# A change to a kernel

A Trainium2 kernel in Tile. Each change is traced through the code before it is run; then its result is given, and at the end why.

## The inputs

From the reference program:

~~~python
D_MODEL = 1024
BATCH = 1
SEQ = 512
DEPTH = 1
DEC_BATCH = 8
DEC_SEQ = 16
PAST_LEN = 1024
CHUNK = 64
N_MEM = 256
EPS = 1e-6
A_HEADS = 8
A_HEAD_DIM = 64
A_WIDTH = A_HEADS * A_HEAD_DIM
A_PAST_CHUNKS = 8
A_WINDOW = A_PAST_CHUNKS * CHUNK
A_BAND = A_WINDOW + CHUNK
A_MAX_REL = 128
A_N_REL = 2 * A_MAX_REL + 1
B_HEADS = 4
B_HEAD_DIM = 128
B_WIDTH = B_HEADS * B_HEAD_DIM
B_CONV = 4
C_HEADS = 16
C_HEAD_DIM = 64
C_INNER = C_HEADS * C_HEAD_DIM
C_GROUPS = 2
C_STATE = 128
C_XBC = C_INNER + 2 * C_GROUPS * C_STATE
C_CONV = 4
X_HEADS = 4
X_HEAD_DIM = D_MODEL // X_HEADS
D_FF = 2816
F_CONV = 3
IN_SPLITS = (3 * A_WIDTH, 3 * B_WIDTH, B_HEADS, B_HEADS, B_WIDTH, C_INNER, C_XBC, C_HEADS, 3 * D_MODEL)
N_IN = 3 * A_WIDTH + 3 * B_WIDTH + 2 * B_HEADS + B_WIDTH + C_INNER + C_XBC + C_HEADS + 3 * D_MODEL
kernel_name = 'hybrid_chunk_stream_encoder_step'
~~~

The reference program's inputs, by name, type and shape:

~~~text
x_prompt: float32 [1, 512, 1024]
x_sample: float32 [8, 16, 1024]
cache_attn_k: float32 [1, 8, 512, 8, 64]
cache_attn_v: float32 [1, 8, 512, 8, 64]
state_b_conv: float32 [1, 8, 3, 1536]
state_b_rec: float32 [1, 8, 4, 128, 128]
state_c_conv: float32 [1, 8, 3, 1536]
state_c_ssm: float32 [1, 8, 16, 64, 128]
state_ffn_conv: float32 [1, 8, 2, 2816]
cache_mem_k: float32 [1, 8, 256, 4, 256]
cache_mem_v: float32 [1, 8, 256, 4, 256]
mem_prompt: float32 [1, 256, 1024]
norm_mix: float32 [1, 1024]
w_in: float32 [1, 1024, 9240]
a_rel_bias: float32 [1, 257, 8]
b_conv_w: float32 [1, 4, 1536]
b_a_log: float32 [1, 4]
b_dt_bias: float32 [1, 4]
b_norm: float32 [1, 128]
c_conv_w: float32 [1, 4, 1536]
c_conv_b: float32 [1, 1536]
c_dt_bias: float32 [1, 16]
c_a_log: float32 [1, 16]
c_d: float32 [1, 16]
c_norm: float32 [1, 1024]
w_br_a: float32 [1, 512, 1024]
w_br_b: float32 [1, 512, 1024]
w_br_c: float32 [1, 1024, 1024]
w_out: float32 [1, 1024, 1024]
norm_x: float32 [1, 1024]
norm_mem: float32 [1, 1024]
wx_q: float32 [1, 1024, 1024]
wx_k: float32 [1, 1024, 1024]
wx_v: float32 [1, 1024, 1024]
wx_o: float32 [1, 1024, 1024]
norm_ffn: float32 [1, 1024]
w_up: float32 [1, 1024, 5632]
f_conv_w: float32 [1, 3, 2816]
f_conv_b: float32 [1, 2816]
w_down: float32 [1, 2816, 1024]
norm_final: float32 [1024]
~~~

## The kernel

This version passes the check below. Parts that the changes do not touch are left out, as marked.

~~~python
from contextlib import ExitStack
import concourse.bass as bass
import concourse.tile as tile
from concourse import mybir
from concourse.masks import make_identity
F32 = mybir.dt.float32
F32R = mybir.dt.float32r
I32 = mybir.dt.int32
AF = mybir.ActivationFunctionType
ALU = mybir.AluOpType
AX = mybir.AxisListType
PSUM = bass.MemoryType.PSUM
DRAM = bass.MemoryType.DRAM
P = 128
D = 1024
NK = 8
NT = 5
TOK = 640
HALF = 320
FF = 2816
NFF = 22
EPS = 1e-6
NEG = -3.0e38
FA, FS, FB, FC, FP, FX = 0.4, 0.8, 0.9, 1.5, 1.4, 0.75
NGA = 4
LS, LC, LX = 2, 2, 3
SKA = 2
MAGIC = float(0x5F3759DF)
NU = 38
NQ = 18
NW = 6
NS = 32
class Enc:
    def __init__(self, ctx, tc, I, O):
        self.tc, self.nc, self.I, self.O = tc, tc.nc, I, O
        e = ctx.enter_context
        self.cst = e(tc.tile_pool(name="cst", bufs=1))
        self.xp4 = e(tc.tile_pool(name="xp4", bufs=4))
        self.up = e(tc.tile_pool(name="up", bufs=NU))
        self.wp = e(tc.tile_pool(name="wp", bufs=NW))
        self.qp = e(tc.tile_pool(name="qp", bufs=NQ))
        self.xpp = e(tc.tile_pool(name="xpp", bufs=2))
        self.sm = e(tc.tile_pool(name="sm", bufs=NS))
        self.ps = e(tc.tile_pool(name="ps", bufs=2, space=PSUM))
        self.dr = e(tc.tile_pool(name="dr", bufs=1, space=DRAM))
        self.n = 0
        self.units, self.posts, self.done, self.credit = [], [], set(), 0.0
    def nm(self, s):
        self.n += 1
        return f"{s}{self.n}"
    def U(self, s, dt=F32, shape=(P, TOK)):
        return self.up.tile(list(shape), dt, name=self.nm(s), tag="U")
    def Q(self, s):
        return self.qp.tile([P, P], F32, name=self.nm(s), tag="Q")
    def SM(self, s, shape, dt=F32):
        return self.sm.tile(list(shape), dt, name=self.nm(s), tag="sm")
    def C(self, s, shape, dt=F32):
        return self.cst.tile(list(shape), dt, name=s, tag=s)
    def PD(self, s):
        return self.ps.tile([P, 2, 512], F32, name=self.nm(s), tag="D", bufs=2)
    def PP(self, s):
        return self.ps.tile([P, 512], F32, name=self.nm(s), tag="P", bufs=4)
    def add(self, name, gen, after=()):
        self.units.append((name, gen, set(after)))
    def tick(self):
        self.posts = [g for g in self.posts if next(g, self) is not self]
    def step(self):
        if not self.units or not self.units[0][2] <= self.done:
            return None
        name, gen, _ = self.units[0]
        for us in gen:
            return us
        while self.posts:
            self.tick()
        self.done.add(name)
        self.units.pop(0)
        return 0.0
    def pump(self, us):
        self.credit += us
        while self.credit > 0:
            c = self.step()
            if c is None:
                self.credit = 0.0
                break
            self.credit -= c
    def need(self, *names):
        for name in names:
            while name not in self.done:
                assert self.step() is not None, name
    def drive(self, gen, k=1.0):
        for us in gen:
            self.pump(us * k)
    def weave(self, *gens, lead=0):
        gens = list(gens)
        for _ in range(lead):
# ... lines 96 to 106 left out
    def fmj(self, wk, X, post, m=P, c=0, nm="fm", split=False):
        ps = self.PD(nm)
        wk = wk() if callable(wk) else wk
        n = len(wk)
        X = X() if callable(X) else X
# ... lines 112 to 122 left out
        if g is not None and next(g, self) is not self:
            self.posts.append(g)
    def tmj(self, wk, X, cb, tiles=range(NT), nm="tm", t0=0):
        wk = wk()
        n = len(wk)
        tiles = list(tiles)
        for i in range(0, len(tiles), 2):
            ps = self.PD(nm)
            pair = tiles[i:i + 2]
            for j, t in enumerate(pair):
                for k in range(n):
                    wh, wl = wk[k]
                    xh, xl = X[k]
                    s = slice((t - t0) * P, (t - t0 + 1) * P)
                    for p, (a, b) in enumerate(((xh, wh), (xl, wh), (xh, wl))):
                        self.mm(ps[:, j, :256], a[:, s], b,
                                start=(k == 0 and p == 0), stop=(k == n - 1 and p == 2))
                    if k % 2:
                        yield 0.64
            self.tick()
            cb(pair, ps)
    def load2(self, out, in_):
        self.nc.sync.dma_start(out, in_)
    def mm(self, out, lhsT, rhs, start=True, stop=True):
        self.nc.tensor.matmul(out, lhsT=lhsT, rhs=rhs, start=start, stop=stop)
    def tr(self, out, in_):
        b = in_.base_partition() if callable(in_.base_partition) else in_.base_partition
        k = in_.shape[0]
        self.nc.tensor.transpose(out, in_, self.ident[b:b + k, b:b + k])
    def tt(self, out, a, b, op, eng=None):
        (eng or self.nc.vector).tensor_tensor(out, a, b, op=op)
    def stt(self, out, a, s, b, op0, op1):
        self.nc.vector.scalar_tensor_tensor(out, a, s, b, op0=op0, op1=op1)
    def act(self, out, in_, f=AF.Copy, **kw):
        self.nc.scalar.activation(out, in_, f, **kw)
    def load(self, out, in_):
        self.nc.sync.dma_start(out, in_)
    def store(self, out, in_):
        self.nc.sync.dma_start(out, in_)
    def split(self, h, l, x, eng=None):
        self.act(h, x)
        self.tt(l, x, h.bitcast(F32), ALU.subtract, eng)
    def rsqrt(self, v_in, scale, eps, post=1.0):
        nc, n = self.nc, v_in.shape[1]
# ... lines 167 to 173 left out
        for _ in range(3):
# ... lines 175 to 180 left out
            return r
        return y
    def sumsq(self, x, acc):
        n = x.shape[1]
        junk = self.Q("junk") if n <= P else self.U("junk", shape=(P, n))
        self.act(junk[:, :n], x, AF.Square, accum_out=acc)
    def weights(self, w, c0, width, k0, nk):
        per = 1024 // P // (width // P) if width >= P else 8
        out = []
        for a in range(0, nk, per):
            n = min(per, nk - a)
            raw = self.wp.tile([P, per, width], F32, name=self.nm("raw"), tag="raw", bufs=2,
                               padded_shape=None)
            src = w[(k0 + a) * P:(k0 + a + n) * P, c0:c0 + width]
            self.load(raw[:, :n, :], src.rearrange("(k p) c -> p k c", p=P))
            out += self.split_w(raw, n, width)
        return out
    def split_w(self, raw, n, width):
        out = []
        half = max(1, raw.shape[1] // 2)
        for b in range(0, n, half):
            m = min(half, n - b)
            h = self.wp.tile([P, half, width], F32R, name=self.nm("wh"), tag="wh")
            l = self.wp.tile([P, half, width], F32R, name=self.nm("wl"), tag="wl")
            x = raw[:, b:b + m, :]
            self.act(h[:, :m, :], x)
            self.last_l = self.nc.gpsimd.tensor_tensor(l[:, :m, :], x, h[:, :m, :].bitcast(F32), op=ALU.subtract)
            out += [(h[:, i, :], l[:, i, :]) for i in range(m)]
        return out
    def setup(self):
        nc, I = self.nc, self.I
        def ones(name):
            t = self.C(name, [P, P])
            nc.gpsimd.memset(t, 1.0)
            return t
        def keep(t, pattern, base, cm, op=ALU.is_ge):
            v = t
            if len(pattern) == 2:
                v = t.rearrange("p (a b) -> p a b", b=pattern[1][1])
            nc.gpsimd.affine_select(out=v, in_=v, pattern=pattern, compare_op=op, fill=0.0,
                                    base=base, channel_multiplier=cm)
        self.one = ones("one")
        self.mi = ones("mi")
        keep(self.mi, [[1, P]], 0, -1)
        self.ms = ones("ms")
        keep(self.ms, [[-1, P]], -1, 1)
        def block(t, b):
            keep(t, [[-b, P // b], [0, b]], 0, 1)
            keep(t, [[b, P // b], [0, b]], b - 1, -1)
        self.blk = ones("blk")
        block(self.blk, 16)
        self.mi_s = self.C("mi_s", [P, P])
        self.ms_s = self.C("ms_s", [P, P])
        self.tt(self.mi_s, self.mi, self.blk, ALU.mult, nc.gpsimd)
        self.tt(self.ms_s, self.ms, self.blk, ALU.mult, nc.gpsimd)
        self.msr, self.ms_sr = self.C("msr", [P, P], F32R), self.C("ms_sr", [P, P], F32R)
        self.act(self.msr, self.ms)
        self.act(self.ms_sr, self.ms_s)
        self.lvl = []
        prev = self.ident
        for s in (1, 2, 4, 8, 16, 32, 64):
            cur = self.one
            if s < 64:
                cur = self.Q("cb")
                nc.gpsimd.memset(cur, 1.0)
                block(cur, 2 * s)
            m = self.C(f"lvl{s}", [P, P])
            self.tt(m, cur, prev, ALU.subtract, nc.gpsimd)
            self.tt(m, m, self.mi, ALU.mult, nc.gpsimd)
            self.lvl.append(m)
            prev = cur
        nc.gpsimd.tensor_scalar(self.lvl[0], self.lvl[0], -1.0, 1.0, op0=ALU.mult, op1=ALU.mult)
        self.blkc = self.C("blkc", [P, 8])
        nc.gpsimd.memset(self.blkc, 1.0)
        keep(self.blkc, [[-16, 8]], 0, 1)
        keep(self.blkc, [[16, 8]], 15, -1)
        self.par = self.C("par", [P, 2])
        v = self.blkc.rearrange("p (a c) -> p c a", c=2)
        nc.vector.tensor_reduce(self.par, v, axis=AX.X, op=ALU.add)
        va = self.Q("va")
        r = 0
        self.vcol = {}
        for name, ap in (("bcw", I["b_conv_w"][0].rearrange("i (f p) -> (i f) p", p=P)),
                         ("ccw", I["c_conv_w"][0].rearrange("i (f p) -> (i f) p", p=P)),
                         ("ccb", I["c_conv_b"].rearrange("o (f p) -> (o f) p", p=P)),
                         ("cn", I["c_norm"].rearrange("o (f p) -> (o f) p", p=P)),
                         ("bn", I["b_norm"])):
            n = ap.shape[0]
            self.load(va[r:r + n, :], ap)
            self.vcol[name] = (0, r)
            r += n
        vb = self.Q("vb")
        q = 0
        for name, ap in (("fcw", I["f_conv_w"][0].rearrange("i (f p) -> (i f) p", p=P)),
                         ("fcb", I["f_conv_b"].rearrange("o (f p) -> (o f) p", p=P))):
            n = ap.shape[0]
            self.load(vb[q:q + n, :], ap)
            self.vcol[name] = (1, q)
            q += n
        self.vec = []
        for j, (t, n) in enumerate(((va, r), (vb, q))):
            ps = self.PP("vps")
            self.tr(ps[:, :n], t[:n, :])
# ... lines 284 to 294 left out
    def vc(self, name, i):
        j, r = self.vcol[name]
        return self.vec[j][:, r + i:r + i + 1]
    def conv_states(self):
        I = self.I
        self.cstate = {}
        for key, name, nf, h in (("b", "state_b_conv", 12, 3), ("c", "state_c_conv", 12, 3),
                                 ("f", "state_ffn_conv", NFF, 2)):
            rows = 8 * h
            dst = self.C(f"st_{key}", [P, nf, rows])
            src = I[name][0].rearrange("b i c -> (b i) c")
            for f0 in range(0, nf, 4):
                n = min(4, nf - f0)
                t = self.U("cs", shape=(P, 512))
                self.load(t[:rows, :n * P], src[:, f0 * P:(f0 + n) * P])
                ps = self.PP("csp")
                for j in range(n):
                    self.tr(ps[:, j * rows:(j + 1) * rows], t[:rows, j * P:(j + 1) * P])
                self.act(dst[:, f0:f0 + n, :], ps[:, :n * rows].rearrange("p (a b) -> p a b", b=rows))
            self.cstate[key] = dst
    def rel_table(self):
        nc = self.nc
        self.relt = self.dr.tile([P, 8, 384], F32, name="relt")
        for i in range(8):
            t = self.U("rel", shape=(P, 384))
            self.load(t[:, 127:384], self.I["a_rel_rev"][i].partition_broadcast(P))
            nc.gpsimd.tensor_copy(t[:, 0:127], t[:, 127:128].broadcast_to([P, 127]))
            self.store(self.relt[:, i, :], t)
    def rel_ap(self, h, nq, c0, n):
        return bass.AP(tensor=self.relt.tensor, offset=self.relt.offset + h * 384 + 127 + c0,
                       ap=[[8 * 384 - 1, nq], [1, n]])
    def grow(self, g):
        out = []
        for j in range(2):
            t = self.U("grow", shape=(P, 512))
            self.load(t, g[j * 512:(j + 1) * 512].partition_broadcast(P))
            out.append(t)
        return out
    def XT(self, nm):
        t = [[self.xp4.tile([P, 4, TOK], F32R, name=self.nm(nm + a), tag="X", bufs=4) for _ in range(2)] for a in "hl"]
        return t, [(t[0][k // 4][:, k % 4, :], t[1][k // 4][:, k % 4, :]) for k in range(NK)]
    def token_norm(self, x, nm):
        nc = self.nc
# ... lines 338 to 350 left out
        for _ in range(3):
# ... lines 352 to 354 left out
    def norm_tile(self, x, g, nm):
        r = self.token_norm(x, nm)
        for j in range(2):
            xn = self.U("xn", shape=(P, 512))
            self.stt(xn, x[j][:, :512], r[:, 0:1], g[j], ALU.mult, ALU.mult)
            ps = self.PP("nps")
            for i in range(4):
                self.tr(ps[:, i * P:(i + 1) * P], xn[:, i * P:(i + 1) * P])
            yield j, ps.rearrange("p (a b) -> p a b", b=P)
    def norm_T(self, x, gain, nm, tiles=range(NT), to=None):
        g = gain
        (H, L), X = to or self.XT(nm)
        for t in tiles:
            s = slice(t * P, (t + 1) * P)
            for j, ps in self.norm_tile(x[t], g, nm):
                self.act(H[j][:, :, s], ps)
                self.tt(L[j][:, :, s], ps, H[j][:, :, s].bitcast(F32), ALU.subtract)
        return X
    def load_x(self, t):
        src = self.I["x_prompt"][0, t * P:(t + 1) * P] if t < 4 else \
            self.I["x_sample"].rearrange("b s d -> (b s) d")
        out = []
        for j in range(2):
            x = self.U("x", shape=(P, 512))
            self.load(x, src[:, j * 512:(j + 1) * 512])
            out.append(x)
        return out
    def conv(self, ps, key, f, hist, taps, bias, lt):
        nc = self.nc
        step = hist + 16
        base = hist + 512
        xp = self.xpp.tile([P, 688], F32, name=self.nm("xp"), tag="xp")
        nc.gpsimd.memset(xp[:, :hist], 0.0)
        smp = xp[:, base:base + 8 * step].rearrange("p (b c) -> p b c", c=step)
        nc.vector.tensor_copy(smp[:, :, :hist], self.cstate[key][:, f, :].rearrange("p (b c) -> p b c", c=hist))
        self.act(xp[:, hist:hist + HALF], ps[:, 0, :HALF])
        self.act(xp[:, hist + HALF:base], ps[:, 1, :192])
        self.act(smp[:, :, hist:], ps[:, 1, 192:HALF].rearrange("p (b c) -> p b c", c=16))
        t, i, nb = lt
        nc.gpsimd.tensor_copy(t[:, i * hist:(i + 1) * hist], xp[:, 512:512 + hist])
        nc.gpsimd.tensor_copy(
            t[:, (nb + 8 * i) * hist:(nb + 8 * i + 8) * hist].rearrange("p (b c) -> p b c", c=hist),
            xp[:, 512 + step:512 + 9 * step].rearrange("p (b c) -> p b c", c=step)[:, :, :hist])
        n = base + 8 * step - hist
        acc = self.xpp.tile([P, 688], F32, name=self.nm("xc"), tag="xc")
# ... lines 400 to 406 left out
    def silu_conv(self, ps, key, f, hist, taps, bias, lt, nm):
        ap, as_ = self.conv(ps, key, f, hist, taps, bias, lt)
        o = self.U(nm)
        os = o[:, 512:].rearrange("p (b c) -> p b c", c=16)
        self.act(o[:, :512], ap, AF.Tanh)
        self.act(os, as_, AF.Tanh)
        self.stt(o[:, :512], o[:, :512], 1.0, ap, ALU.add, ALU.mult)
        self.stt(os, os, 1.0, as_, ALU.add, ALU.mult)
        return o
    def store_conv(self, lt, cols, hist, op, os):
        t, _, nb = lt
        pt = self.PP("cst")
        self.tr(pt[:9 * hist * nb, :P], t[:, :9 * hist * nb])
        o = self.Q("cso")
        self.act(o[:9 * hist * nb, :], pt[:9 * hist * nb, :P])
        s = os[0].rearrange("b i c -> (b i) c")
        for i, c in enumerate(cols):
            self.store(op[0, 0, :, c:c + P], o[i * hist:(i + 1) * hist, :])
            self.store(s[:, c:c + P], o[(nb + 8 * i) * hist:(nb + 8 * i + 8) * hist, :])
    def decays(self, X):
        nc = self.nc
        w = self.I["w_in"][0]
        raw = self.wp.tile([P, 8, 24], F32, name="rawd", tag="raw", bufs=2)
        wv = w.rearrange("(k p) c -> p k c", p=P)
        self.load(raw[:, :, 0:8], wv[:, :, 3072:3080])
        self.load(raw[:, :, 8:24], wv[:, :, 6152:6168])
        h = self.wp.tile([P, 8, 24], F32R, name="rawdh", tag="wh")
        l = self.wp.tile([P, 8, 24], F32R, name="rawdl", tag="wl")
        self.split(h, l, raw, nc.vector)
        yield from self.fmj([(h[:, k, :], l[:, k, :]) for k in range(NK)], X, self.decays_post, m=24, nm="dps")
    def decays_post(self, ps):
# ... lines 438 to 495 left out
        self.dt = self.sp[:, :, 4:20]
    def tr5(self, src, cols=None):
        p1, p2 = self.PP("t5a"), self.PP("t5b")
        for t in range(4):
            self.tr(p1[:, t * P:(t + 1) * P], src(t))
        self.tr(p2[:, :P], src(4))
        return p1, p2
    def gdn_dense(self, h, X):
        nc = self.nc
        w = self.I["w_in"][0]
        bc3 = lambda ap, n: ap.unsqueeze(2).broadcast_to([P, n, P])
        r5 = lambda t: t.rearrange("p (a b) -> p a b", b=P)
        res = self.RB[h] = {}
        lt = self.Q("lt")
        def post(kind):
            f = kind * 4 + h
            def run(ps):
                c = self.silu_conv(ps, "b", f, 3, [self.vc("bcw", i * 12 + f) for i in range(4)], None,
                                   (lt, kind, 3), "bc")
                if kind < 2:
                    res["qk"[kind]] = c
                    if kind == 1:
                        res["kqs"] = self.U("kqs", shape=(P, 8, 2, 16))
                        res["ss"] = self.SM("bss", [P, 2 * NT])
                    nc.gpsimd.tensor_copy(res["kqs"][:, :, 1 - kind, :],
                                          c[:, 512:].rearrange("p (a b) -> p a b", b=16))
                yield
                ss = res["ss"]
                p1, p2 = self.tr5(lambda t: c[:, t * P:(t + 1) * P])
                if kind == 1:
                    o = res["kd"] = self.U("btm")
                    self.act(o[:, :512], p1)
                    self.act(o[:, 512:], p2[:, :P])
                if kind < 2:
                    for t in range(NT):
                        self.sumsq(p1[:, t * P:(t + 1) * P] if t < 4 else p2[:, :P],
                                   ss[:, kind * NT + t:kind * NT + t + 1])
                if kind == 0:
                    r = self.rsqrt(ss, 1.0, EPS)
                    sc = res["sc"] = self.SM("bsc", [P, 5, NT])
                    rq, rk = r[:, :NT], r[:, NT:]
                    self.stt(sc[:, 0, :], ss[:, NT:], EPS, rk, ALU.add, ALU.mult)
                    self.tt(sc[:, 1, :], rk, rk, ALU.mult)
                    self.tt(sc[:, 2, :], sc[:, 1, :], self.kdsc[:, :, h], ALU.mult)
                    self.tt(sc[:, 1, :], sc[:, 1, :], self.beta[:, :, h], ALU.mult)
                    nc.vector.tensor_single_scalar(sc[:, 3, :], rq, P ** -0.5, op=ALU.mult)
                    self.stt(sc[:, 4, :], rq, 1.0 / P ** 2, rq, ALU.mult, ALU.mult)
                if kind < 2:
                    return
                self.store_conv((lt, 0, 3), [j * 512 + h * P for j in range(3)], 3,
                                self.O["b_conv_prompt"], self.O["b_conv_sample"])
                sc = res["sc"]
                self.tt(r5(res["kd"]), r5(res["kd"]), bc3(sc[:, 2, :], NT), ALU.mult, nc.gpsimd)
                o = res["v"] = self.U("btm")
                self.tt(r5(o[:, :512]), r5(p1), bc3(sc[:, 0, 0:4], 4), ALU.mult)
                nc.vector.tensor_scalar(o[:, 512:], p2[:, :P], sc[:, 0, 4:5], None, op0=ALU.mult)
            return run
        def gate(ps):
            gs = self.U("gs")
            gv = gs.rearrange("p (a b) -> p a b", a=2)
            self.act(gv, ps[:, :, :HALF], AF.Tanh, scale=0.5)
            self.stt(gv, gv, 1.0, ps[:, :, :HALF], ALU.add, ALU.mult)
            res["gs"] = gs
        for kind in (1, 0, 2):
            f = kind * 4 + h
            yield from self.fmj(lambda: self.weights(w, 1536 + f * P, P, 0, NK), X, post(kind), nm="bps")
        yield from self.fmj(lambda: self.weights(w, 3080 + h * P, P, 0, NK), X, gate, nm="gps")
    def gdn_solve(self, h):
        nc = self.nc
        R = self.RB[h]
# ... lines 566 to 589 left out
        self.tt(ai[:, 512:], db[:, 512:], self.mi_s, ALU.mult, gp)
        def pair(lf, rf):
            p1, p2 = self.PP("pa"), self.PP("pb")
            for t in range(4):
                self.mm(t5(p1, t), lf(t), rf(t))
            self.mm(p2[:, :P], lf(4), rf(4))
            return p1, p2
# ... lines 597 to 606 left out
        L = self.U("L")
# ... lines 608 to 610 left out
        E = um
        self.tt(r5(E), r5(um), b5(self.lvl[0]), ALU.mult, gp)
        self.tt(r5(E), r5(E), b5(self.ident), ALU.add, gp)
        F = self.U("F")
        Y = self.U("Y")
# ... lines 616 to 642 left out
    def gdn_run(self, h):
        nc, I, O = self.nc, self.I, self.O
        gp = nc.vector
        r5 = lambda t: t.rearrange("p (a b) -> p a b", b=P)
        R = self.RB[h]
# ... lines 648 to 753 left out
    def ssd_pre(self, g, t):
        R = self.RC[g]
# ... lines 756 to 762 left out
        mi, ms = (self.mi_s, self.ms_sr) if smp else (self.mi, self.msr)
        gp = self.nc.gpsimd
        GME = (self.nc.vector, self.nc.gpsimd)
        S = R[t] = {}
# ... lines 767 to 795 left out
    def ssd_run(self, g, t):
        nc, O = self.nc, self.O
        gp = nc.vector
        R = self.RC[g]
# ... lines 800 to 806 left out
        py = self.PP("py")
# ... lines 808 to 841 left out
        nc, I, O = self.nc, self.I, self.O
# ... lines 843 to 856 left out
        src = I["state_c_ssm"][0, :, h0:h0 + 8].rearrange("b (i a) p n -> (a p) b i n", a=2)
# ... lines 858 to 895 left out
    def z_gate(self, g, X):
        w = self.I["w_in"][0]
        ys = self.ys[g]
        for q in range(2):
            def cb(pair, ps):
                n = len(pair)
                zt = self.U("zt", shape=(P, 2, 256))
                self.act(zt[:, :n, :], ps[:, :n, :256], AF.Tanh, scale=0.5)
                self.stt(zt[:, :n, :], zt[:, :n, :], 1.0, ps[:, :n, :256], ALU.add, ALU.mult)
                for j, t in enumerate(pair):
                    yv = ys[t][:, q * 256:(q + 1) * 256]
                    self.tt(yv, yv, zt[:, j, :], ALU.mult)
            yield from self.tmj(lambda: self.weights(w, 3592 + (2 * g + q) * 256, 256, 0, NK), X, cb)
    def c_norm(self, ys):
# ... lines 910 to 917 left out
        Y = []
# ... lines 919 to 935 left out
    def gates(self, X, gcol, tgs, mts):
        w = self.I["w_in"][0]
        for mt in mts:
            def run(ps):
                tg = tgs[mt] = self.U("tg")
                self.act(tg.rearrange("p (a b) -> p a b", a=2), ps[:, :, :HALF], AF.Tanh, scale=0.5)
            yield from self.fmj(lambda: self.weights(w, gcol + mt * P, P, 0, NK), X, run, nm="gps")
    def branch(self, X, Y, wbr, gcol, tgs, first):
        ahead = max(len(tgs), 1)
        yield from self.gates(X, gcol, tgs, range(len(tgs), ahead))
        Y = Y()
        nk = len(Y)
        for mt in range(NK):
            yield from self.gates(X, gcol, tgs, range(mt + ahead, min(mt + ahead + 1, NK)))
            def run(ps):
                tg = tgs.pop(mt)
                tv = tg.rearrange("p (a b) -> p a b", a=2)
                self.stt(tv, tv, 1.0, ps[:, :, :HALF], ALU.add, ALU.mult)
                if first:
                    self.m.append(tg)
                else:
                    self.tt(self.m[mt], self.m[mt], tg, ALU.add)
            if nk == 8:
                wk, c = (lambda: self.weights(wbr, mt * P, P, 0, 8)), 0
            else:
                if mt % 2 == 0:
                    pair = self.weights(wbr, mt * P, 256, 0, nk)
                wk, c = pair, (mt % 2) * P
            yield from self.fmj(wk, Y, run, c=c, nm="pps")
    def halves(self, ys):
        out = []
        for y in ys:
            h, l = self.U("yh", F32R), self.U("yl", F32R)
            self.split(h, l, y)
            out.append((h, l))
        return out
    def attn_v(self, X):
        w = self.I["w_in"][0]
        O = self.O
        V = self.V = [self.U("V", shape=(P, 512)) for _ in range(NT)]
        for c in range(2):
            def cb(pair, ps):
                for j, t in enumerate(pair):
                    self.act(V[t][:, c * 256:(c + 1) * 256], ps[:, j, :256])
            yield from self.tmj(lambda: self.weights(w, 1024 + c * 256, 256, 0, NK), X, cb)
        for t in range(4):
            self.store(O["attn_v_prompt"][0, 0].rearrange("s h d -> s (h d)")[t * P:(t + 1) * P], V[t])
        self.store(O["attn_v_sample"][0].rearrange("b s h d -> (b s) (h d)"), V[4])
    def attn_dense(self, p, X):
        nc, O = self.nc, self.O
        w = self.I["w_in"][0]
        qk = self.QK[p] = []
        if p == 0:
            self.qbd = [self.U("qbd", shape=(P, 2, 8, 32)) for _ in range(2)]
            for i in range(2):
                nc.gpsimd.memset(self.qbd[i], 0.0)
            self.ksm = self.U("ksm", shape=(P, 4, P))
        def post(j):
            def run(ps):
                t = self.U("aqk")
                self.act(t.rearrange("p (a b) -> p a b", a=2), ps[:, :, :HALF], scale=(0.125 if j == 0 else 1.0))
                qk.append(t)
                if j == 0:
                    for h in range(2):
                        nc.vector.tensor_copy(self.qbd[p // 2][64 * h:64 * h + 64, p % 2, :, 16 * h:16 * h + 16],
                                              t[64 * h:64 * h + 64, 512:].rearrange("p (a b) -> p a b", b=16))
                    return
                nc.vector.tensor_copy(self.ksm[:, p, :], t[:, 512:])
                yield
                p1, p2 = self.tr5(lambda i: t[:, i * P:(i + 1) * P])
                kt = self.U("ktm")
                self.act(kt[:, :512], p1)
                self.act(kt[:, 512:], p2[:, :P])
                dst = O["attn_k_prompt"][0, 0].rearrange("s h d -> s (h d)")[:, p * P:(p + 1) * P]
                self.store(dst.rearrange("(t p) c -> p t c", p=P), kt[:, :512].rearrange("p (t c) -> p t c", c=P))
                self.store(O["attn_k_sample"][0].rearrange("b s h d -> (b s) (h d)")[:, p * P:(p + 1) * P], kt[:, 512:])
            return run
        for j in range(2):
            yield from self.fmj(lambda: self.weights(w, j * 512 + p * P, P, 0, NK), X, post(j), nm="aps")
    def softmax(self, e, n, negm, mask=None):
        nc = self.nc
        ss = self.SM("esum", [P, 1])
        self.act(e, e, AF.Exp, bias=negm, accum_out=ss)
        rs = self.SM("ers", [P, 1])
        nc.vector.reciprocal(rs, ss)
        nc.vector.tensor_scalar(e, e, rs, None, op0=ALU.mult)
    def prompt_bias(self, p):
        nc = self.nc
        out = []
        for h in range(2):
            b = self.U("bias", shape=(P, 512))
            self.load(b[:, 256:], self.rel_ap(2 * p + h, P, 0, 256))
            nc.gpsimd.tensor_copy(b[:, 0:256], b[:, 256:257].broadcast_to([P, 256]))
            nc.vector.memset(b[0:64, 448:512], NEG)
            out.append(b)
        return out
    def attn_prompt(self):
        nc = self.nc
        V = self.V
# ... lines 1035 to 1083 left out
    def attn_sample(self):
        nc, I = self.nc, self.I
# ... lines 1086 to 1172 left out
        for b in range(8):
            yield from self.weave(*([scores(b + 1)] if b < 7 else []), out(b), lead=LS if b < 7 else 0)
    def add_proj(self, w, X, x, k0=0, nk=NK, nm="ap", tiles=range(NT), t0=0):
        for c in range(4):
            def cb(pair, ps):
                for j, t in enumerate(pair):
                    xv = x[t][c // 2][:, (c % 2) * 256:(c % 2) * 256 + 256]
                    self.tt(xv, xv, ps[:, j, :256], ALU.add)
            yield from self.tmj(lambda: self.weights(w, c * 256, 256, k0, nk), X, cb, tiles=tiles, nm=nm, t0=t0)
    def mem_norm(self):
        g = self.grow(self.I["norm_mem"][0])
        T = [[self.U("mT" + a, F32R, (P, 2, 256)) for _ in range(4)] for a in "hl"]
        for t in range(2):
            x = []
            for j in range(2):
                x.append(self.U("mx", shape=(P, 512)))
                self.load(x[j], self.I["mem_prompt"][0, t * P:(t + 1) * P, j * 512:(j + 1) * 512])
            s = slice(t * P, (t + 1) * P)
            for j, ps in self.norm_tile(x, g, "mem"):
                for i in range(2):
                    self.act(T[0][2 * j + i][:, :, s], ps[:, 2 * i:2 * i + 2, :])
                for i in range(2):
                    self.tt(T[1][2 * j + i][:, :, s], ps[:, 2 * i:2 * i + 2, :],
                            T[0][2 * j + i][:, :, s].bitcast(F32), ALU.subtract)
        self.MX = [(T[0][k // 2][:, k % 2, :], T[1][k // 2][:, k % 2, :]) for k in range(NK)]
    def mem_kv(self):
        I, O = self.I, self.O
        res = []
        for name, w in (("mem_k_prompt", I["wx_k"][0]), ("mem_v_prompt", I["wx_v"][0])):
            T = [[self.U("mkv", shape=(P, 512)) for _ in range(2)] for _ in range(2)]
            res.append(T)
            dst = O[name][0, 0].rearrange("s h d -> s (h d)")
            for c in range(4):
                def cb(pair, ps):
                    for j, t in enumerate(pair):
                        self.act(T[t][c // 2][:, (c % 2) * 256:(c % 2) * 256 + 256], ps[:, j, :256])
                        if c % 2:
                            self.store(dst[t * P:(t + 1) * P, (c // 2) * 512:(c // 2 + 1) * 512], T[t][c // 2])
                yield from self.tmj(lambda: self.weights(w, c * 256, 256, 0, NK), self.MX, cb, tiles=range(2))
            if w is I["wx_v"]:
                break
            if len(res) == 1:
                K = T
                self.KT = []
        for h in range(4):
            pt = self.PP("mkt")
            for dd in range(2):
                f = 2 * h + dd
                for kt in range(2):
                    self.tr(pt[:, dd * 256 + kt * P:dd * 256 + (kt + 1) * P],
                            K[kt][f // 4][:, (f % 4) * P:(f % 4 + 1) * P])
            o = self.U("mKT", shape=(P, 512))
            self.act(o, pt)
            self.KT.append(o)
        self.MV = res[1]
# ... lines 1228 to 1272 left out
    def cross_sample(self, b, q, OX, S):
        nc, I = self.nc, self.I
# ... lines 1275 to 1279 left out
        R = {}
        def fetch(b):
            K = S["K", b] = []
            for kt in range(2):
                k = [self.U("xck", shape=(P, 512)) for _ in range(2)]
                for i in range(2):
                    self.load2(k[i], ck[b, kt][:, i * 512:(i + 1) * 512])
                K.append(k)
        def scores():
            if b == 0:
                fetch(0)
            K = S["K", b]
# ... lines 1292 to 1358 left out
    def ffn(self, x, X):
        I, O = self.I, self.O
        wu, wd = I["w_up"][0], I["w_down"][0]
        lt = None
        for f0, n in ((0, 8), (8, 8), (16, 6)):
            H = []
            for f in range(f0, f0 + n):
                nb = 4 if f < 20 else 2
                if f % 4 == 0:
                    lt = self.Q("lt")
                s = []
                def gate(ps, f=f, lt=lt, nb=nb, s=s):
                    s.append(self.silu_conv(ps, "f", f, 2, [self.vc("fcw", i * NFF + f) for i in range(3)],
                                            self.vc("fcb", f), (lt, f % 4, nb), "fs"))
                    yield
                    if f % 4 == nb - 1:
                        self.store_conv((lt, 0, nb), [(f - f % 4 + i) * P for i in range(nb)], 2,
                                        O["ffn_conv_prompt"], O["ffn_conv_sample"])
                def up(ps, s=s):
                    t = s[0]
                    sv = t.rearrange("p (a b) -> p a b", a=2)
                    self.tt(sv, sv, ps[:, :, :HALF], ALU.mult)
                    h, l = self.U("hh", F32R), self.U("hl", F32R)
                    self.split(h, l, t)
                    H.append((h, l))
                first = f == 0
                yield from self.fmj(lambda: self.weights(wu, FF + f * P, P, 0, NK), X, gate, nm="fps", split=first)
                yield from self.fmj(lambda: self.weights(wu, f * P, P, 0, NK), X, up, nm="ups", split=first)
            yield from self.add_proj(wd, H, x, k0=f0, nk=n, nm="dn")
    def final(self, x):
        O = self.O
        g = self.grow(self.I["norm_final"])
        for t in range(NT):
            r = self.token_norm(x[t], "fin")
            dst = O["y_prompt"][0, t * P:(t + 1) * P] if t < 4 else O["y_sample"].rearrange("b s d -> (b s) d")
            for j in range(2):
                self.stt(x[t][j], x[t][j], r[:, 0:1], g[j], ALU.mult, ALU.mult)
                self.store(dst[:, j * 512:(j + 1) * 512], x[t][j])
    def run(self):
        I = self.I
        all_ = lambda gen: [None for _ in gen]
        x0 = [self.load_x(0)]
        g = self.grow(I["norm_mix"][0])
        x0 += [self.load_x(t) for t in range(1, NT)]
        self.ident = self.C("ident", [P, P])
        make_identity(self.nc, self.ident)
        X = self.norm_T(x0, g, "xT")
        self.m, self.YA, self.V = [], [], None
        self.QK, self.RB, self.RC, self.YB = {}, {}, {}, {}
        self.ys = [[None] * NT for _ in range(2)]
        w3 = 6168
        self.add("V", self.attn_v(X))
        self.add("A0", self.attn_dense(0, X))
        self.need("V")
        with self.tc.issue_after(self.last_l.ins):
            self.setup()
        self.rel_table()
        self.add("dec", self.decays(X))
        for p in range(1, 4):
            self.add(f"A{p}", self.attn_dense(p, X))
        self.need("A0", "dec")
        self.conv_states()
        self.add("G0", self.gdn_dense(0, X))
        self.add("G1", self.gdn_dense(1, X))
        ta, tb, tc = {}, {}, {}
        self.add("GA", self.gates(X, w3, ta, range(NGA)))
        self.add("BA", self.branch(X, lambda: self.halves(self.YA), I["w_br_a"][0], w3, ta, True), after=("A",))
        self.add("G2", self.gdn_dense(2, X))
        self.add("G3", self.gdn_dense(3, X))
        self.add("S0", self.ssd_dense(0, X))
        self.add("BB", self.branch(X, lambda: self.halves([self.YB[h] for h in range(4)]), I["w_br_b"][0],
                                   w3 + 1024, tb, False), after=("B",))
        self.add("S1", self.ssd_dense(1, X))
        self.add("Z0", self.z_gate(0, X), after=("C0",))
# ... lines 1433 to 1455 left out
        self.add("GC", self.gates(X, w3 + 2048, tc, range(2)))
        self.add("BC", self.branch(X, lambda: self.c_norm(self.ys), I["w_br_c"][0], w3 + 2048, tc, False))
        self.need("BC")
        M = []
        for mt in range(NK):
            h, l = self.U("mh", F32R), self.U("ml", F32R)
            self.act(h, self.m[mt], scale=0.5)
            self.stt(l, self.m[mt], 0.5, h.bitcast(F32), ALU.mult, ALU.subtract)
            M.append((h, l))
        x = [self.load_x(t) for t in range(NT)]
        self.mem_norm()
        all_(self.add_proj(I["w_out"][0], M, x))
        self.add("MK", self.mem_kv())
        X = self.norm_T(x, self.grow(I["norm_x"][0]), "cT")
        self.need("MK")
        q = []
        def q_dense(f):
            def run(ps):
                t = self.U("xq")
                self.act(t.rearrange("p (a b) -> p a b", a=2), ps[:, :, :HALF], scale=0.0625)
                q.append(t)
            yield from self.fmj(lambda: self.weights(I["wx_q"][0], f * P, P, 0, NK), X, run, nm="qps")
        for f in range(NK):
            self.add(f"q{f}", q_dense(f))
        _, OX = self.XT("ox")
        OS = [[self.U("os" + a, F32R, (P, 4, P)) for _ in range(2)] for a in "hl"]
        OS = [(OS[0][k // 4][:, k % 4, :], OS[1][k // 4][:, k % 4, :]) for k in range(NK)]
        S = {}
        self.add("WP", self.add_proj(I["wx_o"][0], OX, x, tiles=range(4)), after=("XP",))
        cur = None
        for i in range(12):
            if i < 4:
                self.need(f"q{2 * i}", f"q{2 * i + 1}")
                nxt = self.cross_prompt(i, q, OX)
            else:
                nxt = self.cross_sample(i - 4, q, OS, S)
            self.drive(self.weave(nxt[0], *([cur[1]] if cur else []), lead=LX if i > 4 else 1))
            cur = nxt
            if i == 4:
                self.done.add("XP")
        self.drive(cur[1])
        self.need("WP")
        self.add("WS", self.add_proj(I["wx_o"][0], OS, x, tiles=(4,), t0=4))
        to = self.XT("fT")
        g = self.grow(I["norm_ffn"][0])
        X = self.norm_T(x, g, "fT", range(4), to)
        self.need("WS")
        self.norm_T(x, g, "fT", (4,), to)
        all_(self.ffn(x, X))
        self.final(x)
_INS = ['x_prompt', 'x_sample', 'cache_attn_k', 'cache_attn_v', 'state_b_conv', 'state_b_rec', 'state_c_conv',
        'state_c_ssm', 'state_ffn_conv', 'cache_mem_k', 'cache_mem_v', 'mem_prompt', 'norm_mix', 'w_in',
        'a_rel_rev', 'b_conv_w', 'b_a_log', 'b_dt_bias', 'b_norm', 'c_conv_w', 'c_conv_b', 'c_dt_bias',
        'c_a_log', 'c_d', 'c_norm', 'w_br_a', 'w_br_b', 'w_br_c', 'w_out', 'norm_x', 'norm_mem', 'wx_q', 'wx_k',
        'wx_v', 'wx_o', 'norm_ffn', 'w_up', 'f_conv_w', 'f_conv_b', 'w_down', 'norm_final']
_OUTS = [
    ("y_prompt", (1, 512, 1024)), ("y_sample", (8, 16, 1024)),
    ("attn_k_prompt", (1, 1, 512, 8, 64)), ("attn_v_prompt", (1, 1, 512, 8, 64)),
    ("b_conv_prompt", (1, 1, 3, 1536)), ("b_rec_prompt", (1, 1, 4, 128, 128)),
    ("c_conv_prompt", (1, 1, 3, 1536)), ("c_ssm_prompt", (1, 1, 16, 64, 128)),
    ("ffn_conv_prompt", (1, 1, 2, 2816)),
    ("mem_k_prompt", (1, 1, 256, 4, 256)), ("mem_v_prompt", (1, 1, 256, 4, 256)),
    ("attn_k_sample", (1, 8, 16, 8, 64)), ("attn_v_sample", (1, 8, 16, 8, 64)),
    ("b_conv_sample", (1, 8, 3, 1536)), ("b_rec_sample", (1, 8, 4, 128, 128)),
    ("c_conv_sample", (1, 8, 3, 1536)), ("c_ssm_sample", (1, 8, 16, 64, 128)),
    ("ffn_conv_sample", (1, 8, 2, 2816)),
]
def build(tc, I, O):
    with ExitStack() as ctx:
        Enc(ctx, tc, I, O).run()
def kernel(**inputs):
# ... lines 1527 to 1534 left out
    arrays, I, O = {}, {}, {}
    for name in _INS:
        a = _np.ascontiguousarray(inputs[name])
        arrays[f"in_{name}_dram"] = a
        I[name] = nc.dram_tensor(f"in_{name}_dram", a.shape, _mybir.dt.from_np(a.dtype), kind="ExternalInput").ap()
    for i, (name, shape) in enumerate(_OUTS):
        O[name] = nc.dram_tensor(f"out_{i}_dram", shape, F32, kind="ExternalOutput").ap()
# ... lines 1542 to 1546 left out
~~~

## The check

Each version is built for the chip and then run in the instruction-level simulator with its race detector on. The run must end, and the outputs must be finite and agree with the reference within bounds. A version can fail by a data race, a semaphore race, a deadlock, NaN or inf, wrong values, a read of memory that it has not written, or a refusal by the build. The simulator fills memory that was never written with NaN and refuses most reads of bytes that still belong to an earlier tile. Tile gives a tile its slot at its first write; tiles of one tag take their slots in the order in which the code first writes them, while other ready work may be reordered; a deadlock over slots is found when the kernel is built.

## Change 1, to the kernel above

~~~diff
--- before.py
+++ after.py
@@ -184,58 +184,68 @@
         n = x.shape[1]
         junk = self.Q("junk") if n <= P else self.U("junk", shape=(P, n))
         self.act(junk[:, :n], x, AF.Square, accum_out=acc)
-    def weights(self, w, c0, width, k0, nk):
-        per = 1024 // P // (width // P) if width >= P else 8
+    def weights(self, w, c0, width, k0, nk, engs=None):
+        per = 8 * P // width
         out = []
         for a in range(0, nk, per):
             n = min(per, nk - a)
-            raw = self.wp.tile([P, per, width], F32, name=self.nm("raw"), tag="raw", bufs=2,
-                               padded_shape=None)
-            src = w[(k0 + a) * P:(k0 + a + n) * P, c0:c0 + width]
-            self.load(raw[:, :n, :], src.rearrange("(k p) c -> p k c", p=P))
-            out += self.split_w(raw, n, width)
+            out += self.split_w(self.raw(w, c0, width, k0 + a, n), n, width, engs)
         return out
-    def split_w(self, raw, n, width):
+    def raw(self, w, c0, width, k0, n):
+        raw = self.wp.tile([P, 8 * P // width, width], F32, name=self.nm("raw"), tag="raw", bufs=2)
+        src = w[k0 * P:(k0 + n) * P, c0:c0 + width]
+        self.load(raw[:, :n, :], src.rearrange("(k p) c -> p k c", p=P))
+        return raw
+    def split_w(self, raw, n, width, engs=None):
         out = []
-        half = max(1, raw.shape[1] // 2)
+        half = raw.shape[1] // 2
         for b in range(0, n, half):
             m = min(half, n - b)
             h = self.wp.tile([P, half, width], F32R, name=self.nm("wh"), tag="wh")
             l = self.wp.tile([P, half, width], F32R, name=self.nm("wl"), tag="wl")
             x = raw[:, b:b + m, :]
             self.act(h[:, :m, :], x)
-            self.last_l = self.nc.gpsimd.tensor_tensor(l[:, :m, :], x, h[:, :m, :].bitcast(F32), op=ALU.subtract)
+            eng = engs[b // half] if engs else self.nc.gpsimd
+            self.tt(l[:, :m, :], x, h[:, :m, :].bitcast(F32), ALU.subtract, eng)
             out += [(h[:, i, :], l[:, i, :]) for i in range(m)]
         return out
-    def setup(self):
-        nc, I = self.nc, self.I
-        def ones(name):
-            t = self.C(name, [P, P])
-            nc.gpsimd.memset(t, 1.0)
-            return t
-        def keep(t, pattern, base, cm, op=ALU.is_ge):
-            v = t
-            if len(pattern) == 2:
-                v = t.rearrange("p (a b) -> p a b", b=pattern[1][1])
-            nc.gpsimd.affine_select(out=v, in_=v, pattern=pattern, compare_op=op, fill=0.0,
-                                    base=base, channel_multiplier=cm)
-        self.one = ones("one")
-        self.mi = ones("mi")
-        keep(self.mi, [[1, P]], 0, -1)
-        self.ms = ones("ms")
-        keep(self.ms, [[-1, P]], -1, 1)
-        def block(t, b):
-            keep(t, [[-b, P // b], [0, b]], 0, 1)
-            keep(t, [[b, P // b], [0, b]], b - 1, -1)
-        self.blk = ones("blk")
-        block(self.blk, 16)
+    def ones(self, name):
+        t = self.C(name, [P, P])
+        self.nc.gpsimd.memset(t, 1.0)
+        return t
+    def keep(self, t, pattern, base, cm):
+        v = t
+        if len(pattern) == 2:
+            v = t.rearrange("p (a b) -> p a b", b=pattern[1][1])
+        self.nc.gpsimd.affine_select(out=v, in_=v, pattern=pattern, compare_op=ALU.is_ge, fill=0.0,
+                                     base=base, channel_multiplier=cm)
+    def block(self, t, b):
+        self.keep(t, [[-b, P // b], [0, b]], 0, 1)
+        self.keep(t, [[b, P // b], [0, b]], b - 1, -1)
+    def masks(self):
+        nc = self.nc
+        self.one = self.ones("one")
+        self.mi = self.ones("mi")
+        self.keep(self.mi, [[1, P]], 0, -1)
+        self.ms = self.ones("ms")
+        self.keep(self.ms, [[-1, P]], -1, 1)
+        self.blk = self.ones("blk")
+        self.block(self.blk, 16)
         self.mi_s = self.C("mi_s", [P, P])
         self.ms_s = self.C("ms_s", [P, P])
         self.tt(self.mi_s, self.mi, self.blk, ALU.mult, nc.gpsimd)
         self.tt(self.ms_s, self.ms, self.blk, ALU.mult, nc.gpsimd)
+        self.blkc = self.C("blkc", [P, 8])
+        nc.gpsimd.memset(self.blkc, 1.0)
+        self.keep(self.blkc, [[-16, 8]], 0, 1)
+        self.keep(self.blkc, [[16, 8]], 15, -1)
+    def levels(self):
+        nc = self.nc
         self.msr, self.ms_sr = self.C("msr", [P, P], F32R), self.C("ms_sr", [P, P], F32R)
         self.act(self.msr, self.ms)
         self.act(self.ms_sr, self.ms_s)
+        self.par = self.C("par", [P, 2])
+        nc.vector.tensor_reduce(self.par, self.blkc.rearrange("p (a c) -> p c a", c=2), axis=AX.X, op=ALU.add)
         self.lvl = []
         prev = self.ident
         for s in (1, 2, 4, 8, 16, 32, 64):
@@ -243,20 +253,15 @@
             if s < 64:
                 cur = self.Q("cb")
                 nc.gpsimd.memset(cur, 1.0)
-                block(cur, 2 * s)
+                self.block(cur, 2 * s)
             m = self.C(f"lvl{s}", [P, P])
             self.tt(m, cur, prev, ALU.subtract, nc.gpsimd)
             self.tt(m, m, self.mi, ALU.mult, nc.gpsimd)
             self.lvl.append(m)
             prev = cur
         nc.gpsimd.tensor_scalar(self.lvl[0], self.lvl[0], -1.0, 1.0, op0=ALU.mult, op1=ALU.mult)
-        self.blkc = self.C("blkc", [P, 8])
-        nc.gpsimd.memset(self.blkc, 1.0)
-        keep(self.blkc, [[-16, 8]], 0, 1)
-        keep(self.blkc, [[16, 8]], 15, -1)
-        self.par = self.C("par", [P, 2])
-        v = self.blkc.rearrange("p (a c) -> p c a", c=2)
-        nc.vector.tensor_reduce(self.par, v, axis=AX.X, op=ALU.add)
+    def params(self):
+        nc, I = self.nc, self.I
         va = self.Q("va")
         r = 0
         self.vcol = {}
@@ -313,13 +318,11 @@
                 self.act(dst[:, f0:f0 + n, :], ps[:, :n * rows].rearrange("p (a b) -> p a b", b=rows))
             self.cstate[key] = dst
     def rel_table(self):
-        nc = self.nc
         self.relt = self.dr.tile([P, 8, 384], F32, name="relt")
-        for i in range(8):
-            t = self.U("rel", shape=(P, 384))
-            self.load(t[:, 127:384], self.I["a_rel_rev"][i].partition_broadcast(P))
-            nc.gpsimd.tensor_copy(t[:, 0:127], t[:, 127:128].broadcast_to([P, 127]))
-            self.store(self.relt[:, i, :], t)
+        t = self.U("rel", shape=(8, 384))
+        self.load(t[:, 127:384], self.I["a_rel_rev"])
+        self.nc.vector.tensor_copy(t[:, 0:127], t[:, 127:128].broadcast_to([8, 127]))
+        self.store(self.relt.rearrange("q h c -> h q c"), t.unsqueeze(1).broadcast_to([8, P, 384]))
     def rel_ap(self, h, nq, c0, n):
         return bass.AP(tensor=self.relt.tensor, offset=self.relt.offset + h * 384 + 127 + c0,
                        ap=[[8 * 384 - 1, nq], [1, n]])
@@ -363,13 +366,14 @@
             yield j, ps.rearrange("p (a b) -> p a b", b=P)
     def norm_T(self, x, gain, nm, tiles=range(NT), to=None):
         g = gain
-        (H, L), X = to or self.XT(nm)
+        to = to or self.XT(nm)
+        (H, L), X = to
         for t in tiles:
             s = slice(t * P, (t + 1) * P)
             for j, ps in self.norm_tile(x[t], g, nm):
                 self.act(H[j][:, :, s], ps)
                 self.tt(L[j][:, :, s], ps, H[j][:, :, s].bitcast(F32), ALU.subtract)
-        return X
+        return to
     def load_x(self, t):
         src = self.I["x_prompt"][0, t * P:(t + 1) * P] if t < 4 else \
             self.I["x_sample"].rearrange("b s d -> (b s) d")
@@ -969,18 +973,18 @@
             self.split(h, l, y)
             out.append((h, l))
         return out
-    def attn_v(self, X):
-        w = self.I["w_in"][0]
+    def attn_v(self, X, wks):
         O = self.O
         V = self.V = [self.U("V", shape=(P, 512)) for _ in range(NT)]
-        for c in range(2):
-            def cb(pair, ps):
-                for j, t in enumerate(pair):
-                    self.act(V[t][:, c * 256:(c + 1) * 256], ps[:, j, :256])
-            yield from self.tmj(lambda: self.weights(w, 1024 + c * 256, 256, 0, NK), X, cb)
-        for t in range(4):
-            self.store(O["attn_v_prompt"][0, 0].rearrange("s h d -> s (h d)")[t * P:(t + 1) * P], V[t])
-        self.store(O["attn_v_sample"][0].rearrange("b s h d -> (b s) (h d)"), V[4])
+        for pair in ((0, 1), (2, 3), (4,)):
+            for c in range(2):
+                def cb(pair, ps):
+                    for j, t in enumerate(pair):
+                        self.act(V[t][:, c * 256:(c + 1) * 256], ps[:, j, :256])
+                yield from self.tmj(lambda: wks[c] if pair != (4,) else wks.pop(0), X, cb, tiles=pair)
+            for t in pair:
+                self.store(O["attn_v_prompt"][0, 0].rearrange("s h d -> s (h d)")[t * P:(t + 1) * P] if t < 4 else
+                           O["attn_v_sample"][0].rearrange("b s h d -> (b s) (h d)"), V[t])
     def attn_dense(self, p, X):
         nc, O = self.nc, self.O
         w = self.I["w_in"][0]
@@ -1399,25 +1403,35 @@
         all_ = lambda gen: [None for _ in gen]
         x0 = [self.load_x(0)]
         g = self.grow(I["norm_mix"][0])
-        x0 += [self.load_x(t) for t in range(1, NT)]
+        w = I["w_in"][0]
+        raws = [self.raw(w, 1024, 256, 4 * a, 4) for a in range(2)]
+        x0 += [self.load_x(t) for t in (1, 2)]
         self.ident = self.C("ident", [P, P])
         make_identity(self.nc, self.ident)
-        X = self.norm_T(x0, g, "xT")
+        self.masks()
+        X = self.norm_T(x0, g, "xT", (0, 1, 2))
+        wv = [[]]
+        while raws:
+            wv[0] += self.split_w(raws.pop(0), 4, 256)
+        wv.append(self.weights(w, 1280, 256, 0, NK))
+        x0 += [self.load_x(t) for t in (3, 4)]
+        self.norm_T(x0, g, "xT", (3, 4), X)
+        X = X[1]
         self.m, self.YA, self.V = [], [], None
         self.QK, self.RB, self.RC, self.YB = {}, {}, {}, {}
         self.ys = [[None] * NT for _ in range(2)]
         w3 = 6168
-        self.add("V", self.attn_v(X))
+        self.add("V", self.attn_v(X, wv))
         self.add("A0", self.attn_dense(0, X))
         self.need("V")
-        with self.tc.issue_after(self.last_l.ins):
-            self.setup()
+        self.params()
         self.rel_table()
         self.add("dec", self.decays(X))
         for p in range(1, 4):
             self.add(f"A{p}", self.attn_dense(p, X))
         self.need("A0", "dec")
         self.conv_states()
+        self.levels()
         self.add("G0", self.gdn_dense(0, X))
         self.add("G1", self.gdn_dense(1, X))
         ta, tb, tc = {}, {}, {}
@@ -1466,7 +1480,7 @@
         self.mem_norm()
         all_(self.add_proj(I["w_out"][0], M, x))
         self.add("MK", self.mem_kv())
-        X = self.norm_T(x, self.grow(I["norm_x"][0]), "cT")
+        _, X = self.norm_T(x, self.grow(I["norm_x"][0]), "cT")
         self.need("MK")
         q = []
         def q_dense(f):
@@ -1498,7 +1512,7 @@
         self.add("WS", self.add_proj(I["wx_o"][0], OS, x, tiles=(4,), t0=4))
         to = self.XT("fT")
         g = self.grow(I["norm_ffn"][0])
-        X = self.norm_T(x, g, "fT", range(4), to)
+        _, X = self.norm_T(x, g, "fT", range(4), to)
         self.need("WS")
         self.norm_T(x, g, "fT", (4,), to)
         all_(self.ffn(x, X))
~~~

### Trace

1. The diff in order, without judgement.
 - `weights`: `per = 8 * P // width`, new `engs` argument, the load moved into `raw`. Tag "raw", bufs 2.
 - `split_w`: `half = raw.shape[1] // 2`, engine chosen by `engs` or GpSimd. Tags "wh" and "wl". `last_l` is gone.
 - `setup` becomes `ones`, `keep`, `block`, `masks`, `levels`, `params`. Tags one, mi, ms, blk, mi_s, ms_s, blkc, msr, ms_sr, par, lvl*, and "Q" for `cb`.
 - `rel_table`: one [8, 384] U tile and one broadcast store to `relt`.
 - `norm_T` returns `to`, with three callers changed.
 - `attn_v`: takes `wks`, pairs outside and column halves inside. PSUM tag "D".
 - `run`: value weights loaded and split early, x tiles in two lots, `norm_T` in two parts, `params`/`levels` moved, `issue_after` removed.

2. `weights` and `raw`. For width 128, `per` is 8, as 1024 // 128 // 1 was. For width 256 it is 4, as 1024 // 128 // 2 was. The tile is [P, 8, 128] or [P, 4, 256], 4096 bytes per partition both ways. With width 256 and nk 8 the loop runs a = 0 and a = 4 with n = 4. The row slices `k0 * P:(k0 + n) * P` get `k0 + a`, so the rows are unchanged. `half` is 4 or 2, never 0 for those widths. `decays` makes its own raw tile and calls `split`, so width 24 does not reach here. The printed direct users agree.

3. `split_w` engine. `engs` is None in every printed call, so GpSimd subtracts SBUF minus SBUF into SBUF through `self.tt(..., eng)`. No PSUM operand appears, so the Trainium skill's rule on PSUM that keeps GpSimd out is kept. `last_l` had one printed reader, the removed `with self.tc.issue_after(self.last_l.ins)`; that was only a queue-ordering edge. Data dependencies of the masks do not rest on it.

4. Masks, `levels`, `params`. `masks()` writes one, mi, ms, blk, mi_s, ms_s, blkc. `levels()` reads `self.ms`, `self.ms_s`, `self.blkc`, `self.ident`, `self.one` and `self.mi`, all written before it. `self.ident` comes from `make_identity` before `norm_T`. `levels` now runs after "dec" is done. Does `decays_post` read `par`, `msr` or `lvl`? Its lines are left out, so nothing is claimed. The printed `gdn_solve`, which uses `lvl[0]`, runs after `levels`. `params()` fills `vcol` and the vectors before "dec" is added.

5. `rel_table`. The load writes columns 127..383 of 8 partitions, 257 entries, matching `A_N_REL` = 257. VectorE copies column 127 into 0..126. All 384 columns are then written. The store walks h, q, c with destination strides 384, 3072, 1 and source step 0 for q. The source's leading dimension is the partition, and each destination element is named once, so the DMA rules hold. `relt[q, h, c]` holds the same values as before. That spot is sound.

6. `norm_T` and its callers. `to` is ((H, L) as a list pair, X list). The first call makes X with tiles 0..2, the second passes `X` as `to` and writes columns 384..639, and `X = X[1]` gives the list. The cT and fT callers unpack with `_, X`. Every column of xT is written ahead of its matmul in program order.

7. `attn_v` indices. At pair (0, 1) and (2, 3), `wks[c]` is read for c = 0, 1. At pair (4,), `wks.pop(0)` gives list 0 and then list 1. `tmj` calls the lambda at once, so late binding does no harm. `ps[:, j, :256]` and `V[t]` columns agree with the old version. Each V tile has both halves written before its store. Values are right if it runs.

8. How many "wh" slots are live? The pool is `self.wp = e(tc.tile_pool(name="wp", bufs=NW))` with `NW = 6`, and `split_w` gives tags "wh" and "wl" no bufs of their own, so each has 6 slots.
 - `raws.pop(0)` first: b = 0 and b = 2, so wh1 (k 0,1), wh2 (k 2,3).
 - Second raw: wh3 (k 4,5), wh4 (k 6,7).
 - `wv.append(self.weights(w, 1280, 256, 0, NK))`: wh5 (k 0,1), wh6 (k 2,3), wh7 (k 4,5), wh8 (k 6,7).
 Eight tiles are wanted from six slots, and likewise for "wl".

9. Can wh7 get the slot of wh1 before it is needed? A slot is freed only after all accessors of its tile. The accessors of wh1 include the k = 0, 1 matmuls of every c = 0 product: pairs (0, 1), (2, 3) and last (4,). Popping the Python list frees nothing by itself. So `self.act(h[:, :m, :], x)` for wh7 must come after the matmuls of pair (4,), c = 0. wh2, wh3 and wh4 are also read by that last c = 0 product, so no slot among the first four comes free earlier. wh5 and wh6 are read by c = 1 up to pair (4,) as well, later still.

10. Could the scheduler run pair (4,), c = 0 ahead of the c = 1 products? The question turns on the PSUM tag: `PD` has `tag="D", bufs=2`. First writes in code order:
 - D1 = (0,1) c0, D2 = (0,1) c1, D3 = (2,3) c0, D4 = (2,3) c1, D5 = (4,) c0, D6 = (4,) c1.
 D1 completes with wh1..wh4 and is evacuated. D2 may take k = 0..3 of its first tile from wh5 and wh6, then stops at k = 4, which reads wh7. D2 cannot finish, so it keeps one slot. D3 can use the other and finish. D4 takes that slot and also stops at k = 4 for wh7. D5 is first written after D4, and both slots are then held by D2 and D4.

11. The cycle closes: wh7 waits for D5's matmuls to release wh1; D5 waits for a D slot; D2 and D4 wait for wh7. Even with the most liberal reordering of ready instructions, no step breaks it. With strict code order it is met sooner, at wh7's write, before the x tiles 3 and 4 are even normalised.

12. Does the old code have the same demand? There, each c made its own four wh tiles inside the `tmj` lambda, after which all five tiles were multiplied for that c. Its c = 1 needed wh7 only after all c = 0 products were issued, and those needed only wh1..wh4. The circular wait comes with the new loop order and the early split.

13. "raw" in the new code: two tiles early, a third (c = 1, a = 0) waits for the first raw's ScalarE and GpSimd reads. Those write wh1, wh2, wl1, wl2, which have slots, so this tag does not block. The fourth raw waits on the second in the same way. U tiles: x 10 and grow 2, plus passing ones such as xn, stay below 38 at that point.

14. Weighing: indices, masks, table and tuple returns hold on the printed lines. The slot cycle over "wh" (and "wl") with "D" is certain on every schedule and is found at build, before any value exists. Forecast: the build stops with a deadlock over slots.

Verdict before the run: it deadlocks (chance of passing: 4 in 100).

### Result

The version deadlocked.

~~~text
DeadlockException: Deadlock detected!
Tile xp536_2413 (needed by I-2414, InstMemset from kernel.py::391) is waiting for a slot of tag 'xp' of pool 'xpp' (bufs=2); all of that tag's slots are held by xp436_2048, xp490_2235.
Tile wh62_272 (needed by I-274, InstActivation from kernel.py::157) is waiting for a slot of tag 'wh' of pool 'wp' (bufs=6); all of that tag's slots are held by wh48_244, wh50_248, wh52_252, wh54_256, wh57_262, wh59_266.
Tile raw119_730 (needed by I-731, InstDMACopy from kernel.py::159) is waiting for a slot of tag 'raw' of pool 'wp' (bufs=2); all of that tag's slots are held by raw112_667, raw61_270.
Tile tm101_577 (needed by I-578, InstMatmult from kernel.py::147) is waiting for a slot of tag 'D' of pool 'ps' (bufs=2); all of that tag's slots are held by tm100_524, tm98_420.
If the tiles on a line above must be live at the same time, raise bufs= for their tag or give some of them another tag.
  line 1556, in kernel: with _tile.TileContext(nc) as tc:
~~~

## Trying a fix

Steps 8 to 11 found it: wh62 is the seventh "wh" tile, wh48 to wh59 hold all six slots, and tm98 and tm100 hold "D" while tm101, pair (4,) with c = 0, waits. The four "wh" and four "wl" tiles of c = 1 need slots elsewhere.

~~~diff
--- before.py
+++ after.py
@@ -185,10 +185,10 @@
         junk = self.Q("junk") if n <= P else self.U("junk", shape=(P, n))
         self.act(junk[:, :n], x, AF.Square, accum_out=acc)
-    def weights(self, w, c0, width, k0, nk, engs=None):
+    def weights(self, w, c0, width, k0, nk, engs=None, new=None):
         per = 8 * P // width
         out = []
         for a in range(0, nk, per):
             n = min(per, nk - a)
-            out += self.split_w(self.raw(w, c0, width, k0 + a, n), n, width, engs)
+            out += self.split_w(self.raw(w, c0, width, k0 + a, n), n, width, engs, new)
         return out
     def raw(self, w, c0, width, k0, n):
@@ -197,11 +197,12 @@
         self.load(raw[:, :n, :], src.rearrange("(k p) c -> p k c", p=P))
         return raw
-    def split_w(self, raw, n, width, engs=None):
+    def split_w(self, raw, n, width, engs=None, new=None):
+        new = new or (lambda s, dt, shape: self.wp.tile(list(shape), dt, name=self.nm(s), tag=s))
         out = []
         half = raw.shape[1] // 2
         for b in range(0, n, half):
             m = min(half, n - b)
-            h = self.wp.tile([P, half, width], F32R, name=self.nm("wh"), tag="wh")
-            l = self.wp.tile([P, half, width], F32R, name=self.nm("wl"), tag="wl")
+            h = new("wh", F32R, (P, half, width))
+            l = new("wl", F32R, (P, half, width))
             x = raw[:, b:b + m, :]
             self.act(h[:, :m, :], x)
@@ -1414,5 +1415,5 @@
         while raws:
             wv[0] += self.split_w(raws.pop(0), 4, 256)
-        wv.append(self.weights(w, 1280, 256, 0, NK))
+        wv.append(self.weights(w, 1280, 256, 0, NK, new=self.U))
         x0 += [self.load_x(t) for t in (3, 4)]
         self.norm_T(x0, g, "xT", (3, 4), X)
~~~

The second column half takes eight tiles of 2048 bytes in U slots of 2560, so only four "wh" and four "wl" tiles stay live and pair (4,) can finish. No pool grows. The U tag holds 10 x, 2 grow, 8 weight and 5 V tiles, 25 of 38, plus passing ones such as xn. The remaining risk is a wrong value or race that the deadlock hid, likely small since the whole kernel was traced. Chance of passing: 86 in 100.

The patched version passed the check.

The run confirms the cure in the simulator; it was not run on a chip. Both early splits and the pair-outer loop stay; what is given up is eight "U" slots until the value products end. Cause: "The four "wh" and four "wl" tiles of c = 1 need slots elsewhere" overstates: six slots per tag leave two tiles of each over. "The whole kernel was traced" also says too much: step 4 claimed nothing about `decays_post`, whose lines are left out. Raising `NW` to 8 would give each tag the two slots it lacks, at 8 KiB more per partition; that was not run, and by the printed pools SBUF has no room for it.

## Why change 1 failed

The rule that decides the case is in the message: a tile waits for a slot while all of its tag's slots are held. `NW` sets that number for both weight tags, and `split_w` takes two tiles of each from one raw tile of width 256. The old loop order protected these lines: `attn_v` finished c = 0 on all five tiles before c = 1 was needed, with four tiles for each half.

On a chip. The build stops while the instructions are being ordered, so no program exists and nothing reaches a chip.

The trace in hindsight. The forecast was right. Steps 8 to 11 decided it, and the message confirms them: the waiting weight tile is the seventh, and the "D" holders are the second and fourth of that tag, with the fifth waiting. Step 13's fourth raw is raw61, which got its slot but could not be split; the raw119 line follows from that. Step 4 left `decays_post` open because its lines are left out; that doubt is answered by the patched version, which passes with `levels` where the change put it.

To carry over. When weights are split ahead and a loop is turned so that both column halves stay in use, count the tiles of their tag live until the last product against its bufs, then follow the waiting tile through the PSUM tag's write order.
